# A change to a kernel

A Trainium2 kernel in raw Bass. Each change is traced through the code before it is run; then its result is given, and at the end why.

## The inputs

From the reference program:

~~~python
D_MODEL = 2048
BATCH = 1
SEQ = 256
DEPTH = 1
MEM_LEN = 256
RWKV_HEADS = 16
RWKV_HEAD_DIM = 64
RWKV_WIDTH = RWKV_HEADS * RWKV_HEAD_DIM
ATT_Q_HEADS = 16
ATT_KV_HEADS = 4
ATT_HEAD_DIM = 64
ATT_WIDTH = ATT_Q_HEADS * ATT_HEAD_DIM
ATT_KV_WIDTH = ATT_KV_HEADS * ATT_HEAD_DIM
MIX_WIDTH = RWKV_WIDTH + ATT_WIDTH
WINDOW = 128
BLOCK = 128
DECAY_RANK = 96
ICLR_RANK = 96
VRES_RANK = 64
GATE_RANK = 256
GN_EPS = 64e-5
RWKV_COLS = 3 * RWKV_WIDTH + 2 * DECAY_RANK + 2 * ICLR_RANK + GATE_RANK
IN_COLS = RWKV_COLS + ATT_WIDTH + 2 * ATT_KV_WIDTH
N_BUCKETS = 32
MAX_DISTANCE = 128
XATT_HEADS = 4
XATT_HEAD_DIM = 128
XATT_WIDTH = XATT_HEADS * XATT_HEAD_DIM
N_GROUPS = 4
EXPERTS_PER_GROUP = 8
TOP_K = 2
D_EXPERT = 512
EPS = 1e-6
NEG_INF = -1e30
kernel_name = "hymba_rwkv7_swa_hmoe_encoder"
~~~

The reference program's inputs, by name, type and shape:

~~~text
x: float32 [1, 256, 2048]
mem: float32 [1, 256, 2048]
w_in: float32 [1, 2048, 5248]
shift_prev: float32 [1, 3712]
shift_next: float32 [1, 3712]
decay_w0: float32 [1, 2, 1024]
decay_w2: float32 [1, 2, 96, 1024]
iclr_a0: float32 [1, 2, 1024]
iclr_a2: float32 [1, 2, 96, 1024]
gate_w2: float32 [1, 256, 1024]
vres_v0: float32 [0, 1024]
vres_w1: float32 [0, 1024, 64]
vres_w2: float32 [0, 64, 1024]
k_k: float32 [1, 1024]
k_a: float32 [1, 1024]
r_k: float32 [1, 1024]
ln_x_gain: float32 [1, 1024]
ln_x_bias: float32 [1, 1024]
att_sink: float32 [1, 16]
att_out_gain: float32 [1, 1024]
rel_bias_table: float32 [32, 16]
w_out: float32 [1, 2048, 2048]
norm_mix: float32 [1, 2048]
norm_xatt: float32 [1, 2048]
mem_norm: float32 [1, 2048]
xatt_wq: float32 [1, 2048, 512]
xatt_wk: float32 [1, 2048, 512]
xatt_wv: float32 [1, 2048, 512]
xatt_wo: float32 [1, 512, 2048]
norm_moe: float32 [1, 2048]
router_coarse_w: float32 [1, 2048, 4]
router_coarse_b: float32 [1, 4]
router_fine_w: float32 [1, 2048, 32]
router_fine_b: float32 [1, 4, 8]
expert_w_gate: float32 [1, 4, 8, 2048, 512]
expert_w_up: float32 [1, 4, 8, 2048, 512]
expert_w_down: float32 [1, 4, 8, 512, 2048]
final_norm: float32 [2048]
~~~

## The kernel

This version passes the check below. Parts that the changes do not touch are left out, as marked.

~~~python
import math
from contextlib import ExitStack
import numpy as np
import concourse.bass as bass
from concourse import mybir
F32 = mybir.dt.float32
I32 = mybir.dt.int32
ALU = mybir.AluOpType
ACT = mybir.ActivationFunctionType
AX = mybir.AxisListType
ds = bass.ds
P = 128
D, T, TB = 2048, 256, 2
KD = D // P
C = 1024
CT = C // P
# ... lines 17 to 20 left out
BAND = 3 * P
# ... lines 22 to 30 left out
NCST = 1225
# ... lines 32 to 36 left out
def constants():
    c = np.zeros((P, NCST), np.float32)
# ... lines 39 to 50 left out
    for b in range(TB):
# ... lines 52 to 61 left out
    return {"cst": c, "bucket": onehot, "band": np.ascontiguousarray(band)}
class Chain:
    def __init__(self, eng, sem):
        self.eng, self.sem, self.base, self.n = eng, sem, 0, 0
    def add(self, ins):
        ins.then_inc(self.sem, 1)
        self.n += 1
    def sync(self):
        self.eng.wait_ge(self.sem, self.base + self.n)
    def link(self, ins):
        self.add(ins)
        self.sync()
    def enter(self, i, per):
        self.before = self.base + self.n
# ... lines 76 to 83 left out
def encoder(nc, a, out):
    with ExitStack() as ctx:
# ... lines 86 to 92 left out
        tokA = sb("tokA", [P, TB, D])
        rest = sb("rest", [P, 40 * T])
# ... lines 95 to 99 left out
        cst = sb("cst_sb", [P, NCST])
# ... lines 101 to 106 left out
        ident = cst[:, ID:ID + P]
        tokB = sw[:].rearrange("p z c t -> p z (c t)")
        ringf = ring[:].rearrange("p s n -> p (s n)")
        tokAf = tokA[:].rearrange("p b d -> p (b d)")
# ... lines 111 to 113 left out
        def slot_d(s):
            return ring[:, s, :].rearrange("p (k n) -> p k n", n=D)
        lw = rkvf[:, 0:3 * C].rearrange("p (j c) -> p j c", j=3)
# ... lines 117 to 126 left out
        bias = late[:, 0:4 * BAND].rearrange("p (i e j) -> p i e j", i=2, e=2)
# ... lines 128 to 173 left out
        M_S1, M_S2 = (rest[:, 24 * T + C * n:24 * T + C * n + C].rearrange("p (k t) -> p k t", t=P) for n in range(2))
# ... lines 175 to 180 left out
        wr = cst[:, BO:BO + KD * NR].rearrange("p (k n) -> p k n", k=KD)
        rb = cst[:, BO + 576:BO + 576 + NR]
        gain_moe = cst[:, BO + 612:BO + 612 + KD]
# ... lines 184 to 196 left out
        sqp = st[:, 40:48]
# ... lines 198 to 201 left out
        def fin_part(b, h, n):
            o = D // 2 * n + F * h
            return tokA[:, b, o:o + F]
        idle = gg[:, 0:2, :].rearrange("p c t -> p (c t)")
        wrel = nc.dram_tensor("wrel", (AH, 512), F32)
        h_dram = nc.dram_tensor("h_dram", (T, D), F32)
# ... lines 208 to 213 left out
        RC = 3 * C
        RA = RC + 640
        stream = [(w_in[:, :, RC:RC + 384], 384), (w_in[:, :, RC + 384:RC + 640], 256), (w_in[:, :, RA + C:RA + C + F], F)]
# ... lines 217 to 220 left out
        stream += [(a["xatt_wo"].rearrange("(k p) n -> p k n", p=P), D)]
# ... lines 222 to 230 left out
        names = """x_in0 x_in1 first_std first_hn part0 part1 part2 cst_in par_in par_in_pool lora_in rel_in wrel_out bias_in0 bias_in1 x2_in mem_in gain_in route_in
        gathered h_out landed_b up_rest dn_lo dn_hi out_done zeroed prm_tr prm_ok dve_chain dve_chain2 act_chain
        sq_done ln_done std_done rw_nrm rw_vare rw_std hn_done hn_tr hn_ev_a hn_ev_v tile_mm tile_ev tile_sh lora_act
# ... lines 234 to 238 left out
        m_gate m_sil m_up m_hg m_tr m_xe m_htr m_hT m_dn m_ya m_yv r_oht r_ohtok r_vals r_pick fin_a row_sum comb added w_part gate_rest fin_o pool_step""".split()
        S = {n: sem(n) for n in names}
# ... lines 241 to 261 left out
            return home[:, F * (k - k0):F * (k - k0) + F]
        def in_k(p):
            return PLACE[p % 4].rearrange("p (k n) -> p k n", n=F)
        def in_d(p):
# ... lines 266 to 271 stand in the diff
            def by(v, n):
                return v.rearrange("(r n) -> r n", n=n)
            todo = [(0, r, by(a[name], P)) for r, name in ((P_MIX, "norm_mix"), (P_XATT, "norm_xatt"), (P_MEM, "mem_norm"), (P_MOE, "norm_moe"))]
            for r, name in ((P_SP, "shift_prev"), (P_SN, "shift_next")):
# ... lines 276 to 281 left out
            for i, r, src in todo[part::3]:
                dst = plow[r:r + 1] if i == 2 else praw[r:r + src.shape[0], i, 0:src.shape[1]]
                eng.dma_start(dst, src).then_inc(S[done], 16)
        @block.sync
# ... lines 286 to 292 stand in the diff
                src, w = stream[n]
                dst = slot_d(s) if w == D else slot_k(s, w)
# ... lines 295 to 300 stand in the diff
                    sp.wait_ge(S["prm_tr"], 1)
                if n == 12:
                    sp.wait_ge(S["rw_yp"], CT)
                if n in (3, 4):
# ... lines 305 to 309 left out
                elif n == 0:
                    for q in range(4):
                        k = slice(4 * q, 4 * q + 4)
# ... lines 313 to 327 left out
            def gate_up_halves(p, name, e):
                for h, done in ((0, HALF_SEM[p % 4]), (1, PLACE_SEM[p % 4])):
                    c = slice(SLOT // 2 * h, SLOT // 2 * h + SLOT // 2)
                    sp.dma_start(PLACE[p % 4][:, c], columns(name, e)[:, c]).then_inc(done, 16)
            def down_columns(p, e):
                v = a["wd"][e].rearrange("(h p c) n -> p h c n", h=2, p=P)
                for n, done in ((0, HALF_SEM[p % 4]), (1, PLACE_SEM[p % 4])):
                    c = slice(D // 2 * n, D // 2 * n + D // 2)
                    for h in range(2):
                        sp.dma_start(in_d(p)[:, 2 * h:2 * h + 2, c], v[:, h, :, c]).then_inc(done, 16)
            def quad(q, j0, begins=False, ends=False):
# ... lines 339 to 351 left out
                if ends:
                    sp.wait_ge(S["m_gate"], j0 + 5)
                    sp.dma_start(gain_fin, bass.AP(tensor=a["final_norm"].tensor, offset=0, ap=[[0, P], [1, D]])).then_inc(S["gain_in"], 16)
# ... lines 355 to 363 left out
            for q in range(4):
# ... lines 365 to 367 left out
                if q == 3:
                    sp.wait_ge(S["xs_tr"], XH)
                    put_ahead(2)
                    for b in range(TB):
                        sp.wait_ge(S["r_rows"], 7 + b)
                        sp.dma_start(hv[:, b], tokB[:, b]).then_inc(S["h_out"], 16)
# ... lines 374 to 389 left out
            for k in range(4):
# ... lines 391 to 394 left out
                c = slice(4 * F * k, 4 * F * k + 4 * F)
                sp.dma_start(PLACE[1][:, c], columns("wg", 2)[:, c]).then_inc(S["gate_rest"] if k < 3 else PLACE_SEM[1], 16)
            for n in range(2):
                c = slice(D // 2 * n, D // 2 * n + D // 2)
                src = a["wu"][2].rearrange("(p k r) n -> p k (r n)", p=P, r=D // F)
# ... lines 400 to 403 left out
            for n in range(2):
                c = slice(D // 2 * n, D // 2 * n + D // 2)
                src = a["wg"][3].rearrange("(p k r) n -> p k (r n)", p=P, r=D // F)
# ... lines 407 to 422 left out
            for b in range(TB):
                for n, done in ((0, "fin_a"), (1, "fin_o")):
                    q = slice(D // 2 * n, D // 2 * n + D // 2)
                    sp.wait_ge(S[done], 2 * b + 2)
                    sp.dma_start(ov[:, b, q], tokA[:, b, q]).then_inc(S["out_done"], 16)
            sp.wait_ge(S["out_done"], 16 * 4)
        @block.gpsimd
        def _(pool):
# ... lines 431 to 438 left out
            pool.wait_ge(S["hn_done"], 1)
# ... lines 440 to 447 left out
            for jq in range(8):
# ... lines 449 to 451 left out
                pool.dma_start(bias[:, jq % 2], toep).then_inc(S[f"bias_in{jq % 2}"], 16)
# ... lines 453 to 455 left out
            eye = cst[:, IC:IC + CH].unsqueeze(1).broadcast_to([P, 2, CH])
            for n in range(4 * CT):
                pool.wait_ge(S["rw_mask"], n + 1)
                pool.tensor_tensor(PRN[1][:, n % 4, :, 1, :], GB[:, n % 4, :, 0, :], eye, ALU.add).then_inc(S["rw_plus"], 1)
                if n % 4 == 3:
                    for b in range(TB):
# ... lines 462 to 476 left out
            pool.dma_start(tokA[:], a["x"].rearrange("(b p) d -> p b d", p=P)).then_inc(S["x2_in"], 16)
# ... lines 478 to 484 left out
            for n in range(8):
                q, b = n // 2, n % 2
                pool.wait_ge(S["xw_add"], n + 1)
                pool.tensor_copy(tokB[:, b, :].rearrange("p (k q) -> p k q", k=KD)[:, :, 32 * q:32 * q + 32],
                                 tokA[:, b, F * q:F * q + F].rearrange("p (q k) -> p k q", k=KD)).then_inc(S["r_rows"], 1)
# ... lines 490 to 496 stand in the diff
            pool.wait_ge(S["r_cnt"], 1)
            pool.wait_ge(S["m_tr"], 1)
            gather()
# ... lines 500 to 519 left out
        def stat(n, k):
            return st[:, n * 6 + 2 * k:n * 6 + 2 * k + 2]
        NORMS = [(tokA, tokB, tokB, hnT, P_MIX), (memtok, memjunk, memtok, memT, P_MEM),
                 (tokA, tokB, tokB, hnT, P_XATT)]
        S_BANK = (4, 0)
        KEYS_AT = (16, 17, 22, 23)
        WO_BANK, TR_BANK = (0, 1, 2, 3, 4, 5, 0, 1), (0, 1, 2, 3, 4, 5, 2, 3)
        @block.scalar
# ... lines 528 to 534 stand in the diff
            log_and_exp()
            eps = dprm[:, 38:39]
            def squares(n, ready, value):
                src, junk = NORMS[n][0], NORMS[n][1]
                act.wait_ge(ready, value)
                for b in range(TB):
                    if n == 1 and b == 1:
                        act.wait_ge(S["sq_done"], 3)
                    A(junk[:, 0 if n == 1 else b, :], src[:, b, :], ACT.Square, accum_out=stat(n, 0)[:, b:b + 1]).then_inc(S["sq_done"], 1)
            def std(n, turn_, ready, value, width=D):
                act.wait_ge(S[ready], value)
                A(stat(n, 2), stat(n, 0), ACT.Ln, scale=1.0 / width, bias=eps).then_inc(S["ln_done"], 1)
                act.wait_ge(S["ln_done"], 2 + turn_)
                A(stat(n, 2), stat(n, 2), ACT.Exp, scale=-0.5).then_inc(S["std_done"], 1)
            def turned(n):
                dst, g = NORMS[n][3], NORMS[n][4]
                for k in range(2, KD, 4):
                    act.wait_ge(S["hn_tr"], KD // 2 * n + k // 2 + 1)
                    for c in (k, k + 1):
                        src = ps[:, k // 2, T * (c % 2):T * (c % 2) + T]
# ... lines 555 to 566 stand in the diff
                act.wait_ge(S["tile_mm"], m + 1)
                if n >= 2:
                    act.wait_ge(S["tile_sh"], n - 1)
                A(raw[0:rows_, n % 2, 1:T + 1], ps[0:rows_, m % 2, 0:T], ACT.Copy).then_inc(S["tile_ev"], 1)
            def lora_out(c):
                act.wait_ge(S["lora_mm"], c + 1)
                for z in range(2):
                    A(sw[:, z, c, :], ps[:, 2 + z, 0:T], ACT.Sigmoid, bias=prm[:, P_W0 + 8 * z + c:P_W0 + 8 * z + c + 1])
                    A(aa[:, z, c, :], ps[:, 4 + z, 0:T], ACT.Sigmoid, bias=prm[:, P_A0 + 8 * z + c:P_A0 + 8 * z + c + 1])
                A(gg[:, c, :], ps[:, 6, 0:T], ACT.Copy).then_inc(S["lora_ev"], 1)
# ... lines 577 to 583 left out
            for m in range(6, 18):
                act.wait_ge(S["tile_mm"], m)
                src = ps[:, (m - 1) % 2, 0:T]
                if m < 8:
                    A(kx[0:64, m - 6, 0, :], src[0:64], ACT.Copy)
                    A(kx[64:128, m - 6, 1, :], src[64:128], ACT.Copy).then_inc(S["tile_ev"], 1)
                elif m < 10:
                    A(vtok[:, m - 8, :], src, ACT.Copy).then_inc(S["tile_ev"], 1)
                else:
                    A(qT[:, m - 10, :], src, ACT.Copy).then_inc(S["tile_ev"], 1)
# ... lines 594 to 597 left out
            def pt_out(i):
# ... lines 599 to 601 left out
                A(probT[:, i % 2].rearrange("p e b q -> p (e b q)"), ps[:, 6 + i % 2, :], ACT.Copy).then_inc(S["pt_ev"], 1)
            def exp_scores(i):
                jq, qb = i // 2, i % 2
                act.wait_ge(S["sc_max"], i + 1)
                for e in range(2):
                    h = 8 * (jq // 4) + jq % 4 + 4 * e
                    ins = A(prob[:, i % 2, e, :], prob[:, i % 2, e, :], ACT.Exp, bias=negm[:, qb, h:h + 1],
                            accum_out=den[:, qb, h:h + 1])
                ins.then_inc(S["pr_done"], 1)
            gam = exps[:, 0:8]
            def exponential(p, n, now=False):
# ... lines 613 to 618 left out
                if n in (3, 7):
                    q = slice(0, 3) if n == 3 else slice(5, 8)
                    A(gam[:, q], exps[:, 16:19] if n == 3 else exps[:, 28:31], ACT.Exp, scale=-C0).then_inc(S["rw_exp"], 1)
                elif n < 8:
                    to, of, sign = ((E_R0, Q0, -1), (E_B0, Q0, 1), (E_A0, QA, -1), None, (E_R1, Q1, -1), (E_B1, Q1, 1), (E_A1, CS1, 1))[n]
                    A(ew[:, to], ew[:, of], ACT.Exp, scale=sign * C0)
            def key_norm(p):
                act.wait_ge(S["rw_n2e"], p + 1)
                A(ew[:, SQ], ew[:, SQ], ACT.Ln).then_inc(S["rw_nrm"], 1)
                act.wait_ge(S["rw_nrm"], 2 * p + 1)
                A(ew[:, SQ], ew[:, SQ], ACT.Exp, scale=-0.5).then_inc(S["rw_nrm"], 1)
            def head_std(p):
                act.wait_ge(S["rw_vare"], p + 1)
                A(VAR, VAR, ACT.Ln).then_inc(S["rw_std"], 1)
                act.wait_ge(S["rw_std"], 2 * p + 1)
                A(VAR, VAR, ACT.Exp, scale=-0.5).then_inc(S["rw_std"], 1)
            for j in range(24):
# ... lines 636 to 640 left out
                if j == 17:
                    act.wait_ge(S["sc_sum"], 17)
                    A(skt, skt, ACT.Exp).then_inc(S["ya_sq"], 1)
                if j == 18:
                    act.wait_ge(S["ya_done"], 18)
                    for b in range(TB):
                        A(yajunk[:, b, :], ya[:, b, :], ACT.Square, accum_out=stat(4, 0)[:, b:b + 1]).then_inc(S["ya_sq"], 1)
                if j == 20:
                    for n in range(8):
                        exponential(0, n, now=True)
                    std(4, 1, "ya_sq", 3, C)
                if j == 21:
                    key_norm(0)
            for c in range(CT):
                act.wait_ge(S["ya_tr"], c // 2 * 2 + 2)
                A(yaT[:, c, :], ps[:, 2 + c // 2, T * (c % 2):T * (c % 2) + T], ACT.Copy,
                  scale=prm[:, P_AG + c:P_AG + c + 1]).then_inc(S["ya_ev"], 1)
            def pair_(p, first, last, next_):
# ... lines 659 to 662 left out
                for g in range(4):
                    act.wait_ge(S["rw_x0"], 4 * p + g + 1)
                    A(XB[:, g], ps[:, 2 * g:2 * g + 2, 0:P], ACT.Copy)
                    A(NB[:, g, 0:P], ps[:, 2 * g, P:T], ACT.Copy).then_inc(S["rw_x0ev"], 1)
                for n in range(24):
# ... lines 668 to 673 left out
                    k = (slice(0, 3, 2), slice(0, 3), slice(0, 3), slice(0, 3), slice(1, 3), slice(1, 2))[l]
                    got = ps[:, 2 * g:2 * g + 2, 0:3 * CH].rearrange("p e (k n) -> p e k n", k=3)
                    ins = A(PRN[(l + 1) % 2][:, g, :, k], got[:, :, k], ACT.Copy)
                    if n in KEYS_AT:
                        ins = A(NB[:, g, P:F - P], ps[:, 2 * g, T:F], ACT.Copy)
# ... lines 679 to 681 left out
                for g in range(4):
                    act.wait_ge(S["rw_xf"], 4 * p + g + 1)
                    A(X[:, g].rearrange("p m e n -> p e m n"), ps[:, 2 * g:2 * g + 2, 0:P].rearrange("p e (m n) -> p e m n", m=2),
                      ACT.Copy).then_inc(S["rw_xe"], 1)
                for i in range(3):
                    for z in range(2):
                        act.wait_ge(S["rw_s"], 6 * p + 2 * i + z + 1)
                        A(SS[:, z, i % 2, :], ps[:, S_BANK[i % 2] + 2 * z, T:T + CH], ACT.Copy).then_inc(S["rw_se"], 1)
# ... lines 690 to 699 left out
            std(1, 2, "sq_done", 4)
            for r in range(KD // 2):
                act.wait_ge(S["hn_tr"], KD // 2 + r + 1)
                for c in (2 * r, 2 * r + 1):
                    src = ps[:, 0, T * (c % 2):T * (c % 2) + T]
                    ins = A(memT[:, c, :], src, ACT.Copy, scale=prm[:, P_MEM + c:P_MEM + c + 1])
                ins.then_inc(S["hn_ev_a"], 1)
            squares(2, S["op_add"], W_ADDS)
            std(2, 3, "sq_done", 6)
            for n in range(2):
                act.wait_ge(S["xk_mm"], n + 1)
                A(kxT[:, 2 * n:2 * n + 2, :].rearrange("p f t -> p (f t)"), ps[:, 0, :], ACT.Copy).then_inc(S["xk_ev"], 1)
            turned(2)
            def queries(f):
                act.wait_ge(S["xk_mm"], 3 + f)
                A(qxT[:, f, :], ps[:, f % 2, 0:T], ACT.Copy).then_inc(S["xk_ev"], 1)
            def exp_head(h):
                act.wait_ge(S["xs_max"], h + 1)
                for b in range(TB):
                    k = 2 * h + b
                    A(xp[:, h, b, :], ps[:, 2 + h % 2, T * b:T * b + T], ACT.Exp, bias=exps[:, 8 + k:9 + k], scale=XD ** -0.5,
                      accum_out=exps[:, 16 + k:17 + k]).then_inc(S["xs_exp"], 1)
            def head_turned(h):
                act.wait_ge(S["xs_tr"], h + 1)
                A(xpT[:, h].rearrange("p b t -> p (b t)"), ps[:, 4 + h % 2, :], ACT.Copy).then_inc(S["xs_trev"], 1)
            def head_out(h):
                act.wait_ge(S["xo_mm"], h + 1)
                A(oT[:, h, :], ps[:, 6 + h % 2, 0:T], ACT.Copy).then_inc(S["xo_ev"], 1)
# ... lines 728 to 739 left out
            def row_squares(n):
                q, b = n // 2, n % 2
                act.wait_ge(S["xw_add"], n + 1)
                act.wait_ge(S["sq_done"], 6 + n)
                A(row_junk, tokA[:, b, F * q:F * q + F], ACT.Square, accum_out=sqp[:, 4 * b + q:4 * b + q + 1]).then_inc(S["sq_done"], 1)
            def rows_turned(n, c0=0):
# ... lines 746 to 748 left out
                A(hnT[:, k:k + 4 - c0, P * b:P * b + P], src, ACT.Copy).then_inc(S["r_ev"], 1)
# ... lines 750 to 752 left out
                row_squares(n)
                rows_turned(n - 2)
            rows_turned(5)
# ... lines 756 to 762 stand in the diff
            ac.link(A(rt[:, 100:108].rearrange("p (b n) -> p b n", b=2), rt[:, 100:108].rearrange("p (b n) -> p b n", b=2), ACT.Exp))
            A(rt[:, 108:110], rt[:, 108:110], ACT.Exp).then_inc(S["r_oh"], 1)
            act.wait_ge(S["r_cntv"], 1)
            blocks = act.value_load(nblk[0:1, 0:1], min_val=1, max_val=T // CAP)
            with act.Fori(0, blocks) as b:
                def square(k, n, t, h):
                    o = 4 * t + 2 * n + h
                    return A(rows_junk[:, k % 4, :], fin_part(t, h, n), ACT.Square, accum_out=sqp[:, o:o + 1])
                def table(d):
                    duo = b * (NE // 2) + d
                    act.wait_ge(S["r_tab"], duo + 1)
                    for e in range(2):
                        for h in range(2):
                            ins = A(tab[CAP * h:CAP * h + CAP, ds(2 * d + e, 1)].rearrange("p o v -> p (o v)"),
                                    ps[CAP * e:CAP * e + CAP, 6, 3 * e:3 * e + 3], ACT.Copy)
                    ins.then_inc(S["r_tabok"], 1)
                def turned_rows(j, duo):
                    act.wait_ge(S["r_oht"], duo + 1)
                    act.wait_ge(S["comb"], 4 * j + 4)
                    for e in range(2):
                        for h in range(2):
                            ins = A(OHT[CAP * h:CAP * h + CAP, e], ps[CAP * e:CAP * e + CAP, 7, 0:T], ACT.Copy)
                    ins.then_inc(S["r_ohtok"], 1)
                def job(d, i, first=False, last=False):
# ... lines 787 to 797 left out
                    A(sil, ps[:, 0, 0:T], ACT.Silu, scale=tab[:, ds(e, 1), 2]).then_inc(S["m_sil"], 1)
                    act.wait_ge(S["comb"], 4 * j + 2)
                    act.wait_ge(S["m_dn"], 2 * j + 2)
                    A(ysb[:, 0:F], ps[:, 4, :], ACT.Copy).then_inc(S["m_ya"], 1)
                    if last:
# ... lines 803 to 808 left out
                        A(ysb[:, F:2 * F], ps[:, 5, :], ACT.Copy).then_inc(S["m_yv"], 1)
# ... lines 810 to 813 left out
                with act.Fori(1, NE // 2 - 1) as d:
                    job(d, 0)
                    job(d, 1)
                job(NE // 2 - 1, 0)
# ... lines 818 to 824 stand in the diff
            for i, (n, t, h) in enumerate(FIN):
                if i < 4:
                    continue
                act.wait_ge(S["added"], blocks * (8 * NE) + (i + 1))
                square(i, n, t, h).then_inc(S["sq_done"], 1)
                if i == 6:
                    last_std(0)
            def scaled(t, h):
                A(fin_part(t, h, 0), gained[:, t, F * h:F * h + F], ACT.Copy, scale=stat(5, 2)[:, t:t + 1]).then_inc(S["fin_a"], 1)
# ... lines 834 to 841 left out
        def _(dve):
# ... lines 843 to 845 left out
            def normed(n):
                src, _, dst, _, _ = NORMS[n]
                dve.wait_ge(S["std_done"], n + 1)
                for b in range(TB):
                    ins = V.tensor_scalar(dst[:, b, :], src[:, b, :], stat(n, 2)[:, b:b + 1], None, ALU.mult)
                    if b == 0:
                        dc.add(ins)
                    else:
                        ins.then_inc(S["hn_done"], 1)
# ... lines 855 to 859 left out
                    for c in (k, k + 1):
                        src = ps[:, k // 2, T * (c % 2):T * (c % 2) + T]
                        ins = V.tensor_scalar(dst[:, c, :], src, prm[:, g + c:g + c + 1], None, ALU.mult)
                    ins.then_inc(S["hn_ev_v"], 1)
# ... lines 864 to 870 stand in the diff
            low = ps[:, 7, 208:214].rearrange("p (j i) -> p i j", i=2)
            dc.add(V.tensor_copy(prm[:, P_SP + 24:P_SP + 27], low[:, 0, :]))
            V.tensor_copy(prm[:, P_SN + 24:P_SN + 27], low[:, 1, :]).then_inc(S["prm_ok"], 1)
            dve.wait_ge(S["prm_ok"], 2)
            dc.sync()
            turned(0)
            dc.link(V.tensor_tensor(dprm[:, 0:30], prm[:, P_SP:P_SP + 30], prm[:, P_SN:P_SN + 30], ALU.add))
            dc.link(V.tensor_scalar(dprm[:, 0:30], dprm[:, 0:30], -1.0, 1.0, ALU.mult, ALU.add))
            dc.link(V.tensor_scalar(dprm[:, 30:38], prm[:, P_KA:P_KA + 8], -1.0, 1.0, ALU.mult, ALU.add))
            def shift(m, n, dst, col, rows_, scratch):
                dve.wait_ge(S["tile_ev"], m + 1)
                r, o = raw[0:rows_, n % 2], scratch[0:rows_, n % 2]
                dc.link(V.tensor_scalar(o, r[:, 1:T + 1], dprm[0:rows_, col:col + 1], None, ALU.mult))
                dc.link(V.scalar_tensor_tensor(o, r[:, 0:T], prm[0:rows_, P_SP + col:P_SP + col + 1], o, ALU.mult, ALU.add))
                V.scalar_tensor_tensor(dst, r[:, 2:T + 2], prm[0:rows_, P_SN + col:P_SN + col + 1], o, ALU.mult, ALU.add).then_inc(S["tile_sh"], 1)
            dve.wait_ge(S["hn_done"], 1)
# ... lines 887 to 896 left out
            def biased(i):
                jq, qb = i // 2, i % 2
                h = 8 * (jq // 4) + jq % 4
                hs = slice(h, h + 5, 4)
# ... lines 901 to 907 left out
                keys = slice(last, last - T if last >= T else None, -1)
                V.scalar_tensor_tensor(pr, ps[:, 4 + i % 2, :].rearrange("p (e j) -> p e j", e=2), 0.125,
                                       bias[:, jq % 2, :, keys], ALU.mult, ALU.add).then_inc(S["sc_sum"], 1)
                dve.wait_ge(S["sc_sum"], i + 1)
                dc.link(V.tensor_reduce(negm[:, qb, hs], pr, AX.X, ALU.max))
                dc.link(V.tensor_tensor(negm[:, qb, hs], negm[:, qb, hs], sinkb[:, hs], ALU.max))
# ... lines 914 to 928 left out
            dc.link(V.tensor_tensor(den, den, skt, ALU.add))
            dc.link(V.reciprocal(den, den))
            dve.wait_ge(S["ya_done"], 16)
            for b in range(TB):
# ... lines 933 to 940 left out
            def halves(f):
                for e in range(2):
                    f(e, slice(CH * e, CH * e + CH))
            def keys(p):
                dc.link(V.tensor_scalar(ew[:, KKR], tile_of(rkv, p + 8), of(P_KK, p), None, ALU.mult))
                V.tensor_tensor(ew[:, SQ], ew[:, KKR], ew[:, KKR], ALU.mult).then_inc(S["rw_sq"], 1)
            def sums(p, z):
                dc.add(V.tensor_tensor_scan(ew[:, CS0 + z], cst[:, SM:SM + T], tile_of(sw[:, z], p), 0.0, ALU.mult, ALU.add))
# ... lines 949 to 971 left out
            def bonus_terms(p):
                dc.sync()
                dc.link(V.tensor_tensor(ew[:, BON], ew[:, KD0], ew[:, KD1], ALU.add))
# ... lines 975 to 990 left out
            def products_bk(p, z, signal=True):
                eb = E_B0 if z == 0 else E_B1
                dc.add(V.tensor_tensor(BT[:, z, :], ew[:, KKR], ew[:, eb], ALU.mult))
                dc.link(V.tensor_tensor(KT[:, z, :], ew[:, KD0 + z], ew[:, eb], ALU.mult))
# ... lines 995 to 997 left out
                else:
                    dc.link(ins)
# ... lines 1000 to 1005 left out
            def deviation(p, src):
                dve.wait_ge(S["rw_yp"], p + 1)
                dc.link(V.scalar_tensor_tensor(DEV, src, -1.0 / 64, Yp, ALU.mult, ALU.add))
# ... lines 1009 to 1013 left out
            def normed_head(p):
                dc.sync()
                dc.link(V.tensor_tensor(DEV, DEV, VAR, ALU.mult))
                dc.add(V.tensor_scalar(DEV, DEV, of(P_LG, p), of(P_LB, p), ALU.mult, ALU.add))
            def gated(p):
                dc.sync()
                dc.link(V.tensor_tensor(DEV, DEV, BNS, ALU.add))
# ... lines 1021 to 1028 left out
            def mask(p, g):
                z = g // 2
                mk = cst[:, MK + P * z:MK + P * z + P].unsqueeze(1).unsqueeze(1).broadcast_to([P, 2, 2, P])
# ... lines 1032 to 1034 left out
            def w_t1(n, k=slice(0, CT)):
# ... lines 1036 to 1047 left out
            def pair_(p, first, last, next_):
# ... lines 1049 to 1081 left out
                for g in range(4):
# ... lines 1083 to 1089 left out
                    V.scalar_tensor_tensor(TT[:, g, :], cst[:, IC:IC + CH], gam_now[:, 4 * z + 1 + b:4 * z + 2 + b],
# ... lines 1091 to 1104 left out
                dc.link(V.tensor_tensor(Yp[:, CH:T], Yp[:, CH:T], ps[:, 5, T + CH:2 * T], ALU.add))
# ... lines 1106 to 1115 left out
            for b in range(TB):
                V.tensor_scalar(ya[:, b, :], ya[:, b, :], stat(4, 2)[:, b:b + 1], None, ALU.mult).then_inc(S["ya_hn"], 1)
# ... lines 1118 to 1173 left out
            def w_add(n, b, j, x):
                o = F * n + T * j
                w_op(tokA[:, b, o:o + T], tokA[:, b, o:o + T], x)
# ... lines 1177 to 1180 left out
            for n in range(4):
                dve.wait_ge(landed[where[L_OUT + n]], arrived[L_OUT + n])
                if n == 0:
# ... lines 1184 to 1186 left out
                    w_t1(n, slice(0, CT - 1))
# ... lines 1188 to 1190 left out
                    w_t1(n, slice(CT - 1, CT))
# ... lines 1192 to 1223 left out
            def memory_block(n, rows_):
                lo, hi = slice(0, T), slice(T, 2 * T)
# ... lines 1226 to 1248 left out
            for h in range(XH):
                dve.wait_ge(S["xs_mm"], h + 1)
                m_ = exps[:, 8 + 2 * h:10 + 2 * h]
                dc.link(V.tensor_reduce(m_, ps[:, 2 + h % 2, :].rearrange("p (b m) -> p b m", b=2), AX.X, ALU.max))
# ... lines 1253 to 1255 left out
                dc.link(V.reciprocal(dn, dn))
                for b in range(TB):
# ... lines 1258 to 1263 left out
            def row_rstd():
                dve.wait_ge(S["sq_done"], 14)
                V.tensor_reduce(stat(3, 0), sqp.rearrange("p (b q) -> p b q", b=2), AX.X, ALU.add).then_inc(S["row_sum"], 1)
                dve.wait_ge(S["std_done"], 4)
            def logits(b):
                dve.wait_ge(S["r_mm"], b + 1)
                dc.add(V.scalar_tensor_tensor(lg[:, b], ps[:, 6 + b, 0:NR], stat(3, 2)[:, b:b + 1], rb, ALU.mult, ALU.add))
# ... lines 1271 to 1273 left out
            for n in range(8):
                b, q = n % 2, slice(F * (n // 2), F * (n // 2) + F)
                dve.wait_ge(S["xw_mm"], n + 1)
                V.tensor_tensor(tokA[:, b, q], tokA[:, b, q], ps[:, WO_BANK[n], :], ALU.add).then_inc(S["xw_add"], 1)
# ... lines 1278 to 1286 left out
            before_ = cst[:, LT:LT + 64].rearrange("p (x y) -> p x y", x=8)
            def ranks(x, n, pairs, out_):
# ... lines 1289 to 1293 left out
                for b in range(TB):
                    dc.add(V.tensor_tensor(pairs[:, b, :, n:2 * n], pairs[:, b, :, n:2 * n], before_[:, 0:n, 0:n], ALU.mult))
                dc.sync()
                dc.link(V.tensor_reduce(out_, pairs, AX.X, ALU.add))
# ... lines 1298 to 1302 left out
            dc.link(V.tensor_scalar(goh, rank[:, :, 0:NG], 0.0, None, ALU.is_equal))
            t4 = t32.rearrange("p b (g x) -> p b g x", g=NG)
            for b in range(TB):
                dc.add(V.tensor_tensor(t4[:, b], fl[:, b], goh[:, b].unsqueeze(2).broadcast_to([P, NG, EPG]), ALU.mult))
            dc.sync()
            dc.link(V.tensor_reduce(fs, t32.rearrange("p b (g x) -> p b x g", g=NG), AX.X, ALU.add))
# ... lines 1309 to 1311 left out
            dc.link(V.tensor_scalar(both, rank, 2.0, None, ALU.is_lt))
            MM = rs(452, NE)
            for b in range(TB):
# ... lines 1315 to 1331 left out
            dc.link(V.tensor_reduce(f2, two, AX.X, ALU.add))
# ... lines 1333 to 1338 left out
            dc.link(V.tensor_tensor(pos, ps[:, 1, 0:2 * NE].rearrange("p (b n) -> p b n", b=2), free, ALU.add))
            def one_hot(t, d):
                pb = pos[:, t, ds(2 * d, 2)].unsqueeze(2).broadcast_to([P, 2, CAP])
                iota = cst[:, IO:IO + CAP].unsqueeze(1).broadcast_to([P, 2, CAP])
# ... lines 1343 to 1346 left out
            dc.link(V.tensor_reduce(cnt[:, 4:5], ps[:, 3, 0:NE], AX.X, ALU.max))
            dc.link(V.tensor_tensor(cnt[:, 0:4], cnt[:, 4:5].broadcast_to([P, 4]), cst[:, TH:TH + 4], ALU.is_gt))
            dc.link(V.tensor_reduce(cnt[:, 5:6], cnt[:, 0:4], AX.X, ALU.add))
# ... lines 1350 to 1360 left out
            dc.link(V.tensor_tensor(w1, w1, pg, ALU.mult))
            dc.link(V.reciprocal(w1, w1))
            dc.link(V.tensor_tensor(w1, w1, stat(3, 2).unsqueeze(2), ALU.mult))
            dc.link(V.tensor_tensor(w2, w1, ex, ALU.mult))
            M1, M2 = rs(260, NE), rs(324, NE)
            for b in range(TB):
# ... lines 1367 to 1371 left out
            for b in range(TB):
                dc.add(V.tensor_copy(vals[:, b, :, 0], cst[:, TV + b:TV + b + 1].broadcast_to([P, NE])))
                dc.add(V.tensor_scalar(t32[:, b], M2[:, b], w2[:, b], None, ALU.mult))
                dc.add(V.tensor_copy(vals[:, b, :, 2], stat(3, 2)[:, b:b + 1].broadcast_to([P, NE])))
            dc.sync()
            for b in range(TB):
                dc.add(V.scalar_tensor_tensor(vals[:, b, :, 1], M1[:, b], w1[:, b], t32[:, b], ALU.mult, ALU.add))
            dc.sync()
            dve.sem_inc(S["added"], 8)
# ... lines 1381 to 1390 left out
            with dve.Fori(0, blocks) as b:
# ... lines 1392 to 1396 left out
                        V.tensor_tensor(fin_part(t, h, n), fin_part(t, h, n), ps[:, banks[q][h], :], ALU.add).then_inc(S["added"], 1)
                def job(d, i, first=False, last=False):
# ... lines 1399 to 1420 left out
                        add_rows(j - 1, 3, COMB_BANK)
                    if last:
                        dc.link(V.tensor_scalar(pos, pos, -float(CAP), None, ALU.add))
                        one_hot(0, 0)
                        one_hot(1, 0).then_inc(S["r_ohv"], 1)
                        add_rows(j, 0, LAST_BANK)
                        add_rows(j, 1, LAST_BANK)
                        dve.wait_ge(S["gain_in"], 16 * b + 16)
                        dve.wait_ge(S["added"], 8 * j + 12)
                        for t in range(TB):
                            for h in range(2):
                                V.tensor_tensor(gained[:, t, F * h:F * h + F], fin_part(t, h, 0), gain_fin[:, F * h:F * h + F], ALU.mult)
                    if last:
                        picked(duo + 1)
                        add_rows(j, 2, LAST_BANK)
# ... lines 1436 to 1452 left out
            def last_sum(t, squares):
                dve.wait_ge(S["sq_done"], squares)
                V.tensor_reduce(stat(5, 0)[:, t:t + 1], sqp[:, 4 * t:4 * t + 4], AX.X, ALU.add).then_inc(S["row_sum"], 1)
            def scaled(t, h):
                V.scalar_tensor_tensor(fin_part(t, h, 1), fin_part(t, h, 1), stat(5, 2)[:, t:t + 1],
                                       gain_fin[:, D // 2 + F * h:D // 2 + F * h + F], ALU.mult, ALU.mult).then_inc(S["fin_o"], 1)
# ... lines 1459 to 1466 left out
        @block.tensor
        def _(pe):
            mm = nc.tensor.matmul
            tr = nc.tensor.transpose
# ... lines 1471 to 1477 stand in the diff
                src = NORMS[n][2]
                for k in range(KD):
                    for b in range(TB):
                        o = T * (k % 2) + P * b
# ... lines 1482 to 1486 left out
            def first_turn(b, k):
                o = T * (k % 2) + P * b
                return tr(ps[:, k // 2, o:o + P], tokB[:, b, P * k:P * k + P], ident)
            pe.wait_ge(S["cst_in"], 16)
            pe.wait_ge(S["first_hn"], 1)
# ... lines 1492 to 1495 left out
            for i in range(2):
                tr(ps[:, 7, P * i:P * i + P], praw[:, i, :], ident)
            for j in range(3):
                ins = tr(ps[:, 7, 208 + 2 * j:210 + 2 * j], plow[:, j:j + 4 * DR - 2:3], ident[0:2, 0:2])
# ... lines 1500 to 1505 stand in the diff
            pe.wait_ge(S["prm_ok"], 2)
            for k in (KD - 2, KD - 1):
                for b in range(TB):
                    ins = first_turn(b, k)
# ... lines 1510 to 1525 left out
                view = slot_k(s, w)
                return lambda *x: n if x[0] == 0 else view[:, x[1], o:o + (n - 1) * step + 1:step]
            def leave(s, m):
                pe.wait_ge(S["tile_mm"], m)
# ... lines 1530 to 1536 stand in the diff
                    pe.wait_ge(S["lora_ev"], c)
                q = slice(P * c, P * c + P)
                for j in range(3):
                    for g in range(4):
                        r = slice(32 * g, 32 * g + 32)
# ... lines 1542 to 1555 left out
            for b in range(TB):
# ... lines 1557 to 1579 left out
            def turn_p(i):
# ... lines 1581 to 1583 left out
                for e in range(2):
                    for b in range(TB):
# ... lines 1586 to 1588 left out
            def values(i):
# ... lines 1590 to 1593 left out
                for e in range(2):
                    for b in range(TB):
# ... lines 1596 to 1598 left out
            ones2 = cst[:, BO:BO + P]
# ... lines 1600 to 1622 left out
            for c in range(CT):
                for b in range(TB):
# ... lines 1625 to 1639 left out
            def half_of(c):
                return slice(CH * c, CH * c + CH)
            def pair_(p, first, last):
                pe.wait_ge(S["rw_prep"], p + 1)
                for g in range(4):
# ... lines 1645 to 1655 left out
                    for i, keys_ in enumerate((BT, KT)):
                        for c in range(2):
                            t = slice(P * b + CH * c, P * b + CH * c + CH)
# ... lines 1659 to 1755 left out
                for b in range(TB):
# ... lines 1757 to 1842 left out
            def memory_turn(r):
                if r == 0:
                    pe.wait_ge(S["hn_done"], 2)
                else:
                    pe.wait_ge(S["hn_ev_a"], 4 + r)
                for c in (2 * r, 2 * r + 1):
                    for b in range(TB):
# ... lines 1850 to 1878 left out
            def keys_turned(n):
                for f in (2 * n, 2 * n + 1):
                    for b in range(TB):
# ... lines 1882 to 1901 left out
            pe.wait_ge(S["hn_done"], 3)
# ... lines 1903 to 1905 left out
            def scored(h):
# ... lines 1907 to 1909 left out
                for b in range(TB):
                    ins = mm(ps[:, 2 + h % 2, T * b:T * b + T], qxT[:, h, P * b:P * b + P], kxT[:, h, :], start=True, stop=True)
                ins.then_inc(S["xs_mm"], 1)
            def head_turn(h):
# ... lines 1914 to 1916 left out
                for m in range(TB):
                    for b in range(TB):
# ... lines 1919 to 1921 left out
            def valued(h):
# ... lines 1923 to 1925 left out
                for m in range(TB):
# ... lines 1927 to 1945 left out
            def attended(n, heads=range(XH)):
                b, q = n % 2, slice(F * (n // 2), F * (n // 2) + F)
# ... lines 1948 to 1953 left out
            def row_turn(n):
# ... lines 1955 to 1960 left out
                for i in range(4):
                    o = F * (n // 2) + P * i
                    bank = TR_BANK[n] + (n == 7 and i >= 2)
                    ins = tr(ps[:, bank, P * i:P * i + P], tokA[:, b, o:o + P], ident)
# ... lines 1965 to 2008 left out
            su, on = cst[:, SU:SU + P], cst[:, ON:ON + P]
            def stay_warm(n):
                for _ in range(WARM_ROUTE[n]):
                    mm(ps[:, 5, 0:T], ident, cst[:, ID:ID + T], start=True, stop=True)
# ... lines 2013 to 2046 left out
            def combine(i, q, banks):
                n, t = q // 2, q % 2
                for h in range(2):
                    rows_ = slice(CAP * h, CAP * h + CAP)
                    ins = mm(ps[:, banks[q][h], :], OHT[rows_, i, P * t:P * t + P], ysb[rows_, F * n:F * n + F], start=True, stop=True)
                ins.then_inc(S["comb"], 1)
            def pick(duo):
                pe.wait_ge(S["r_ohv"], duo + 1)
                pe.wait_ge(S["r_ohtok"], duo + 1)
                for t in range(TB):
                    ins = mm(ps[:, 7, 0:1], OH[:, t].rearrange("p e c -> p (e c)"), cst[:, TV + t:TV + t + 1], start=t == 0, stop=t == 1)
                ins.then_inc(S["r_pick"], 1)
            def table(d):
                for t in range(TB):
# ... lines 2061 to 2070 left out
            with pe.Fori(0, blocks) as b:
                def job(quad, r, first=False, last=False):
# ... lines 2073 to 2138 left out
                    if i == 0:
                        pe.wait_ge(S["r_cnt"], duo + 1)
                        for t in range(TB):
# ... lines 2142 to 2162 left out
                    for n in range(2):
# ... lines 2164 to 2169 left out
                        for k in range(4):
# ... lines 2171 to 2175 left out
                            for h in range(2):
                                o = D // 2 * n + F * h
# ... lines 2178 to 2201 left out
def kernel(**inputs):
# ... lines 2203 to 2212 left out
    for n, w in (("wg", (NE, D, F)), ("wu", (NE, D, F)), ("wd", (NE, F, D)), ("bf", (NE,))):
# ... lines 2214 to 2218 left out
    out = nc.dram_tensor("out", (T, D), F32, kind="ExternalOutput").ap()
    encoder(nc, aps, out)
    r = run(nc, [{f"in_{n}": v for n, v in arrays.items()}], core_ids=[0])
    return r.results[0]["out"].reshape(1, T, D)
~~~

## The check

Each version is built for the chip and then run in the instruction-level simulator with its race detector on. The run must end, and the outputs must be finite and agree with the reference within bounds. A version can fail by a data race, a semaphore race, a deadlock, NaN or inf, wrong values, a read of memory that it has not written, or a refusal by the build. The simulator fills memory that was never written with NaN and refuses most reads of bytes that still belong to an earlier tile. The race detector takes semaphore waits and drains, with what follows from them, as order. Queue order serves between TensorE's matmuls and transposes, except in the row-tile case below; on another engine it does not order a compute instruction's write after an earlier compute instruction's read, whatever the distance. It also counts as data races, when nothing orders them, two engines on one PSUM bank and 32-partition quadrant, reads included; two matmuls from different row tiles of one tiling mode into one bank and quadrant; and two Pool instructions in which different Q7 cores both read or both write the same 16 partitions, the cores being counted from each operand's start partition. A wait on an engine's compute instruction covers its earlier compute instructions. Most reads of SBUF or PSUM bytes last written under another tensor's name are refused, padding included.

## Change 1, to the kernel above

~~~diff
--- before.py
+++ after.py
@@ -266,6 +266,8 @@
             return PLACE[p % 4].rearrange("p (k n) -> p k n", n=D)
         HALF_SEM = (S["x_in0"], S["x_in1"], S["part1"], S["part2"])
         HALF_BASE = 16
+        S["second_hn"] = S["row_sum"]
+        FRONT = (S["gain_in"], S["h_out"])
         LAST_DOWN = (5, 2, 11, 8)
         block = ctx.enter_context(nc.Block())
         def rows(eng, part, done="par_in"):
@@ -286,7 +288,9 @@
         def _(sp):
             xv = a["x"].rearrange("(b p) d -> p b d", p=P)
             for b in range(TB):
-                sp.dma_start(tokA[:, b], xv[:, b]).then_inc(S[f"x_in{b}"], 16)
+                for h in range(2):
+                    c = slice(C * h, C * h + C)
+                    sp.dma_start(tokA[:, b, c], xv[:, b, c]).then_inc(S[f"x_in{b}"] if h else FRONT[b], 16)
             rows(sp, 1)
             for n in range(19):
                 s = where[n]
@@ -295,6 +299,7 @@
                 if uses[n] > 1:
                     sp.wait_ge(used[s], uses[n] - 1)
                 if n == 2:
+                    sp.dma_start(cst[:, P:NCST], a["cst"][:, P:NCST]).then_inc(S["lora_in"], 16)
                     for q, name in ((0, "decay_w2"), (64, "iclr_a2")):
                         sp.dma_start(lw[q:q + 64], a[name].rearrange("z (i j) c -> (z i) j c", j=3)).then_inc(S["lora_in"], 16)
                     sp.dma_start(gw2, a["gate_w2"].rearrange("(k p) c -> p k c", p=P)).then_inc(S["lora_in"], 16)
@@ -490,7 +495,7 @@
             pool.wait_ge(S["r_mm"], 1)
             pool.memset(xg, 0.0).then_inc(S["zeroed"], 1)
             pool.wait_ge(S["zeroed"], 5)
-            pool.wait_ge(S["h_out"], 16 * TB)
+            pool.wait_ge(S["h_out"], 16 + 16 * TB)
             def gather():
                 pool.indirect_dma_start(xg, None, h_dram.ap(), bass.IndirectOffsetOnAxis(sidx[:, 0:1], 0),
                                         bounds_check=T - 1, oob_is_err=False).then_inc(S["gathered"], 16)
@@ -528,7 +533,7 @@
         def _(act):
             ac = Chain(act, S["act_chain"])
             A = nc.scalar.activation
-            act.dma_start(cst[:], a["cst"]).then_inc(S["cst_in"], 16)
+            act.dma_start(cst[:, 0:P], a["cst"][:, 0:P]).then_inc(S["cst_in"], 16)
             rows(act, 0)
             def log_and_exp():
                 nc.scalar.add_instruction(mybir.InstLoadActFuncSet(name=nc.get_next_instruction_name(), act_func_set_id=LOG_EXP_SET))
@@ -555,12 +560,19 @@
                         ins = A(dst[:, c, :], src, ACT.Copy, scale=prm[:, g + c:g + c + 1])
                     ins.then_inc(S["hn_ev_a"], 1)
             for b in range(TB):
+                one = slice(b, b + 1)
+                act.wait_ge(FRONT[b], 16)
+                ac.link(A(tokB[:, b, 0:C], tokA[:, b, 0:C], ACT.Square, accum_out=stat(0, 0)[:, one]))
+                ac.add(A(stat(0, 1)[:, one], stat(0, 0)[:, one], ACT.Identity, scale=1.0 / D, bias=eps))
                 act.wait_ge(S[f"x_in{b}"], 16)
-                A(tokB[:, b, :], tokA[:, b, :], ACT.Square, accum_out=stat(0, 0)[:, b:b + 1]).then_inc(S["sq_done"], 1)
+                A(tokB[:, b, C:D], tokA[:, b, C:D], ACT.Square, accum_out=sqp[:, one]).then_inc(S["sq_done"], 1)
+                ac.sync()
                 act.wait_ge(S["sq_done"], b + 1)
-                A(stat(0, 2)[:, b:b + 1], stat(0, 0)[:, b:b + 1], ACT.Ln, scale=1.0 / D, bias=eps).then_inc(S["ln_done"], 1)
+                A(stat(0, 2)[:, one], sqp[:, one], ACT.Ln, scale=1.0 / D, bias=stat(0, 1)[:, one]).then_inc(S["ln_done"], 1)
                 act.wait_ge(S["ln_done"], b + 1)
-                A(stat(0, 2)[:, b:b + 1], stat(0, 2)[:, b:b + 1], ACT.Exp, scale=-0.5).then_inc(S["first_std"], 1)
+                A(stat(0, 2)[:, one], stat(0, 2)[:, one], ACT.Exp, scale=-0.5).then_inc(S["first_std"], 1)
+            act.wait_ge(S["first_std"], 2)
+            A(tokB[:, 1, C:D], tokA[:, 1, C:D], ACT.Copy, scale=stat(0, 2)[:, 1:2]).then_inc(S["second_hn"], 1)
             act.wait_ge(S["prm_ok"], 1)
             turned(0)
             def tile_raw(m, n, rows_):
@@ -756,7 +768,7 @@
             rows_turned(6)
             row_squares(7)
             rows_turned(7, 2)
-            std(3, 4, "row_sum", 1)
+            std(3, 4, "row_sum", 2)
             for n in ("m_sil", "m_ya", "r_ohtok"):
                 act.sem_inc(S[n], 1)
             act.wait_ge(S["r_m"], 1)
@@ -818,7 +830,7 @@
                 job(NE // 2 - 1, 1, last=True)
             def last_std(t):
                 one = slice(t, t + 1)
-                act.wait_ge(S["row_sum"], t + 2)
+                act.wait_ge(S["row_sum"], t + 3)
                 A(stat(5, 2)[:, one], stat(5, 0)[:, one], ACT.Ln, scale=1.0 / D, bias=eps).then_inc(S["ln_done"], 1)
                 act.wait_ge(S["ln_done"], 7 + t)
                 A(stat(5, 2)[:, one], stat(5, 2)[:, one], ACT.Exp, scale=-0.5).then_inc(S["std_done"], 1)
@@ -864,7 +876,8 @@
             for b in range(TB):
                 one = slice(b, b + 1)
                 dve.wait_ge(S["first_std"], b + 1)
-                V.tensor_scalar(tokB[:, b, :], tokA[:, b, :], stat(0, 2)[:, one], None, ALU.mult).then_inc(S[("first_hn", "hn_done")[b]], 1)
+                c = slice(0, C if b else D)
+                V.tensor_scalar(tokB[:, b, c], tokA[:, b, c], stat(0, 2)[:, one], None, ALU.mult).then_inc(S[("first_hn", "hn_done")[b]], 1)
             dve.wait_ge(S["prm_tr"], 1)
             V.tensor_copy(prm[:, 0:208], ps[:, 7, 0:208]).then_inc(S["prm_ok"], 1)
             dve.wait_ge(S["prm_ok"], 1)
@@ -1471,7 +1484,7 @@
             pe.wait_ge(S["zeroed"], 2)
             for _ in range(TINY):
                 mm(ps[0:32, 6, 0:1], idle[:, 0:32], idle[:, 0:1], start=True, stop=True)
-            pe.wait_ge(S["x_in0"], 16)
+            pe.wait_ge(FRONT[0], 16)
             for _ in range(WARM_START):
                 mm(ps[:, 6, 0:T], idle[:, 0:P], idle[:, T:2 * T], start=True, stop=True)
             def turn(n):
@@ -1500,6 +1513,8 @@
             ins.then_inc(S["prm_tr"], 1)
             pe.wait_ge(S["hn_done"], 1)
             for k in range(KD - 2):
+                if k == CT:
+                    pe.wait_ge(S["second_hn"], 1)
                 ins = first_turn(1, k)
                 if k % 2:
                     ins.then_inc(S["hn_tr"], 1)
@@ -1530,7 +1545,7 @@
                 pe.sem_inc(used[s], 1)
             def lora_up(c):
                 if c == 0:
-                    pe.wait_ge(S["lora_in"], 48)
+                    pe.wait_ge(S["lora_in"], 64)
                     pe.wait_ge(S["lora_act"], 2)
                     pe.wait_ge(S["rel_ok"], 1)
                 if c >= 1:
~~~

### Trace

1. The hunks in order.
- Setup: `S["second_hn"]` becomes an alias of `S["row_sum"]`, and `FRONT` is `(S["gain_in"], S["h_out"])`.
- SP x load: four DMAs into halves of `tokA[:, b]`. Front halves count on `FRONT[b]`, back halves on `x_in{b}`.
- SP at n == 2: a DMA of `cst[:, P:NCST]`, +16 on `lora_in`.
- Pool: the `h_out` wait goes from 32 to 48.
- ACT: its `cst` DMA shrinks to columns 0:P.
- ACT front: squares by halves through `stat(0, 0)`, `stat(0, 1)` and `sqp`, plus a scaled copy of `tokB[:, 1, C:D]` that raises `second_hn`.
- ACT: `row_sum` waits go up by one in `std(3, ...)` and `last_std`.
- DVE: for b = 1 it scales columns 0:C only.
- PE: the warm-up waits `FRONT[0]`; k == CT waits `second_hn`; `lora_up(0)` waits 64.

2. x load. Front of b=0: `gain_in` 0 → 16. Back: `x_in0` 0 → 16. Front of b=1: `h_out` 0 → 16. Back: `x_in1` 0 → 16. `HALF_BASE = 16` assumes that `x_in0` and `x_in1` carry 16 each from the x load, and they still do. Each semaphore has one x DMA on it, so reaching 16 means that all of that DMA landed, as the Trainium skill's DMA page says of the full count.

3. ACT arithmetic. `stat(0, k)` is `st[:, 2k:2k+2]`, so `stat(0, 1)` is columns 2:4 and `stat(0, 2)` 4:6, while `sqp` is `st[:, 40:48]`. The final value is Ln(sum_back/D + (sum_front/D + eps)), the same as before. Is `stat(0, 1)` complete when it serves as the bias? `ac.link` covers the first square, `ac.add` counts the Identity, and `ac.sync()` stands before the Ln. The back sum is covered by `act.wait_ge(S["sq_done"], b + 1)`. Closed by those three lines. `sqp` columns 0 and 1 are rewritten by `row_squares` on the same engine much later, after further ACT waits on its own increments.

4. tokB halves. For b=1, ACT's squares write junk into 0:C and C:D. DVE overwrites 0:C after `first_std` 2, and a wait on that ACT instruction covers the earlier squares. ACT overwrites C:D after its own `first_std` 2 wait, which covers the square. The two engines write disjoint columns.

5. PE turn for b=1. k = 0..7 reads columns 0:1024, all from DVE, ordered by `hn_done` 1. k = 8 = CT starts at column 1024, and `pe.wait_ge(S["second_hn"], 1)` precedes it. k = 14 and 15 come later on PE, past that wait. Each reader has its writer's wait.

6. row_sum. Increments are now 1 (ACT), 2 (`row_rstd`), 3 and 4 (`last_sum`). The waits are 1 on PE, 2 in `std(3, ...)`, and t + 3 = 3 and 4 in `last_std`. Can `row_rstd` supply the 1 that PE expects? It needs `sq_done` 14, long after the first turn. The counts agree.

7. Constants. `lora_in` had three DMAs (two in the loop over q, one for `gw2`), 48. The new one makes 64, and the PE wait says 64. The later readers of `cst` beyond P, such as `sums` on DVE with `cst[:, SM:...]` and Pool's `eye` after `rw_mask`, depend on the lora outputs, which follow this PE wait. The value of ID is on a line left out, so the first transposes' columns cannot be placed from print.

8. h_out. The front adds 16; the two `hv` DMAs add 32; the total is 48. Pool waits `16 + 16 * TB` = 48. `gather()` therefore still sees both halves of `h_dram` written. This alias was compensated.

9. gain_in. The other half of `FRONT` needs the same compensation. The increments are `sp.dma_start(tokA[:, 0, 0:C], ...)` +16 at the start, then in each pass of the block loop `sp.dma_start(gain_fin, ...).then_inc(S["gain_in"], 16)`. The printed wait is `dve.wait_ge(S["gain_in"], 16 * b + 16)`, and no hunk touches it.
Trip b = 0: before the gain DMA the semaphore is already 16, and the wait asks for 16. It passes at once. The load brings the count only to 32.
Trip b = 1, where it runs: the wait asks 32, met by trip 0's load, while this trip's makes 48. Each trip is one DMA short. Before the change trip 0 went 0 → 16 and the wait was exact, so nothing else had counted there.

10. Is the read of `gain_fin` ordered in another way? The reader is `V.tensor_tensor(gained[...], fin_part(t, h, 0), gain_fin[...], ALU.mult)`. Its other wait is `added` 8j + 12, which counts DVE's own adds. Those adds follow PE's `comb`, and that chain stems from matmuls and weight DMAs with their own semaphores. SP issues the gain load after `m_gate` j0 + 5, but issue says nothing of landing, and the DMA page of the Trainium skill states that DMAs through the same engine are not ordered and that completion is known from the full count of that DMA's semaphore. No printed line carries the completion of this DMA to DVE. The final `scaled` on DVE also reads `gain_fin`, with the same want.

11. Could this be classed as a semaphore fault instead? The front increment landed long before, since ACT and PE waited for it, so the 16 is met by one definite increment. What remains is the DMA's write of `gain_fin` against DVE's read of it, with nothing between. In practice the load may land early and the values be right, but the race detector judges by order, not by luck.

12. Forecast. Splitting the norm, moving the constants and renumbering `row_sum` and `h_out` hold on the printed lines. The reused `gain_in` leaves its consumer's threshold one load low on every pass. The first expected failure is a data race on `gain_fin` between SP's DMA and DVE's multiply into `gained`.

Verdict before the run: it fails with a data race (chance of passing: 6 in 100).

### Result

The version failed with a data race.

~~~text
RaceCondition: Single-core race (core 0)
READ(rest) without proper synchronization with prior op WRITE(rest) that updates gain_in to 32, but this READ only waited on gain_in >= 16. The prior op is SDMA packets on HWDGE queue of SP (qSPDynamicHW) engines 0,1,2,3,4,5,6,7,8,9,10,11,12,13,14,15 (#183 on engine 0).
Prior Instruction I-306 :  SP DMACopy wait:S[m_gate]>=33 out=[dt.float32@rest_set+8192:[[10240, 128], [1, 2048]]] in=[dt.float32@in_final_norm_set:[[0, 128], [1, 2048]]] queue=qSPDynamicHW mode=Copy oob_is_err=True cce_op=AluOpType.bypass single_packet=False ant_dge_precooked=True  update:S[gain_in]+=16
Current Instruction I-4046 : DVE TensorTensor wait:S[added]>=R[DVE_tmp_4043] out=[dt.float32@wide_set+2048:[[8192, 128], [1, 512]]] in=[dt.float32@tokA_set:[[4096, 128], [1, 512]], dt.float32@rest_set+8192:[[10240, 128], [1, 512]]] op=AluOpType.mult 
~~~

## Trying a fix

Step 9 found it. I-306 is SP's `gain_fin` load, raising `gain_in` to 32; I-4046 is DVE's multiply into `gained`, covered only to 16. `FRONT[0]` supplied that 16, so the DVE threshold needs 16 more on every trip, as the `h_out` wait already got.

~~~diff
--- before.py
+++ after.py
@@ -1439,5 +1439,5 @@
                         add_rows(j, 0, LAST_BANK)
                         add_rows(j, 1, LAST_BANK)
-                        dve.wait_ge(S["gain_in"], 16 * b + 16)
+                        dve.wait_ge(S["gain_in"], 16 * b + 32)
                         dve.wait_ge(S["added"], 8 * j + 12)
                         for t in range(TB):
~~~

Trip 0 now waits for 32 and a following trip for 48, so each `gain_fin` load lands before DVE's multiply and the later `scaled`. The front load plus one load per trip supplies exactly those counts, so no deadlock should follow. The `h_out` and `row_sum` thresholds were already raised. What remains is a `gain_in` wait on a left-out line, or a fault in the tail that the race hid; both look unlikely. Chance of passing: 91 in 100.

The patched version passed the check.

The passing run confirms that `16 * b + 32` restores the order of the `gain_fin` load before DVE's reads, and that no later fault was hidden; it was not run on a chip. This cures the fault: the wait again counts this trip's own load, no order beyond that is added, and the whole change stays. How many block trips the check ran is not shown, so the thresholds of later trips rest on the count of one gain load in each trip; SP's calls that issue it stand on left-out lines.

## Why change 1 failed

The deciding rule is from the DMA page of the Trainium skill: only the full completion count shows that a DMA's data has landed. Where an earlier DMA counts on the same semaphore, the threshold of a wait for the later one has to include both. Before the change the x load did not count on `gain_in`, so `16 * b + 16` matched the gain loads exactly. By the same rule a chip has the hazard, since DVE could multiply by stale bytes of `rest`.

The trace in hindsight. The forecast was right. Step 9 decided it by running the counter, and step 10 looked for another order and found none printed.

Step 7 left the value of `ID` open, its line being left out. The patched version differs from the failing one in that one wait and passed, which settles for the simulator the `cst` split, the `second_hn` alias and the counts of 48 on `h_out` and 64 on `lora_in`, though no run tested those hunks one by one. Step 10's remark on the final `scaled` reader concerns the same missing wait, not a second fault.

To carry over. When a change adds an earlier increment, from a DMA or from an engine, to a semaphore that a later producer already uses, add it to every wait for that later producer, loop-indexed ones included; here `row_sum` and `h_out` were raised and `gain_in` was not.
